# A change to a kernel

A Trainium2 kernel in raw Bass. Each change is traced through the code before it is run; then its result is given, and at the end why.

## The inputs

From the reference program:

~~~python
D_MODEL = 1024
BATCH = 1
SEQ = 512
DEPTH = 2
CHUNK = 64
N_MIXERS = 2
N_A = (DEPTH + 1) // 2
N_B = DEPTH // 2
N_HEADS_A = 16
HEAD_DIM_A = D_MODEL // N_HEADS_A
Q_BLOCK = 128
D_RNN = D_MODEL
N_BLOCKS_B = 8
BLOCK_B = D_RNN // N_BLOCKS_B
CONV_B = 4
LRU_C = 8.0
D_FF = 2816
CONV_F = 3
D_PLE = 256
LN_EPS = 1e-5
ALPHA = (2.0 * DEPTH) ** 0.25
BETA = (8.0 * DEPTH) ** -0.25
kernel_name = "fox_rglru_deepnorm_convffn_hybrid"
~~~

The reference program's inputs, by name, type and shape:

~~~text
x: float32 [1, 512, 1024]
p: float32 [2, 1, 512, 256]
a_w_in: float32 [1, 1024, 3088]
a_b_f: float32 [1, 16]
a_w_out: float32 [1, 1024, 1024]
b_w_in: float32 [1, 1024, 2048]
b_conv_w: float32 [1, 4, 1024]
b_conv_b: float32 [1, 1024]
b_w_a: float32 [1, 8, 128, 128]
b_b_a: float32 [1, 8, 128]
b_w_i: float32 [1, 8, 128, 128]
b_b_i: float32 [1, 8, 128]
b_lam: float32 [1, 1024]
b_w_out: float32 [1, 1024, 1024]
f_w_up: float32 [2, 1024, 5632]
f_conv_w: float32 [2, 3, 5632]
f_conv_b: float32 [2, 5632]
f_w_down: float32 [2, 2816, 1024]
ln1_g: float32 [2, 1024]
ln1_b: float32 [2, 1024]
ln2_g: float32 [2, 1024]
ln2_b: float32 [2, 1024]
ple_w: float32 [2, 256, 1024]
ple_gate_w: float32 [2, 1024, 1024]
ple_gate_b: float32 [2, 1024]
~~~

## The kernel

This version passes the check below. Parts that the changes do not touch are left out, as marked.

~~~python
from contextlib import ExitStack
import concourse.bass as bass
from concourse import mybir
F32 = mybir.dt.float32
F32R = mybir.dt.float32r
BF16 = mybir.dt.bfloat16
ALU = mybir.AluOpType
ACT = mybir.ActivationFunctionType
AX_X = mybir.AxisListType.X
P = 128
SEQ = 512
D_MODEL = 1024
DEPTH = 2
HEADS = 16
HEAD_DIM = D_MODEL // HEADS
# ... lines 16 to 19 left out
LN_EPS = 1e-5
ALPHA = (2.0 * DEPTH) ** 0.25
KT = D_MODEL // P
FT = D_FF // P
PAIRS = HEADS // 2
QT = SEQ // P
UNIT = KT * P
TOGETHER = 5
OUT_TOGETHER = (5, 7)
SHIFT_TILES = 3
SLOTS = 4
# ... lines 31 to 36 stand in the diff
def _columns():
    at = 0
    for layer in range(DEPTH):
        for name, n in (("ln1_g", KT), ("ln1_b", KT), ("ln2_g", KT), ("ln2_b", KT), ("gate_b", KT),
                        ("conv", 2 * FT * (CONV_F + 1))):
            COLS[name, layer] = at
            at += n
# ... lines 44 to 47 left out
N_COLS = _columns()
class Phase:
# ... lines 50 to 54 left out
    def fills(self, i, r):
        s = self.slots[r]
        return i * self.slots.count(s) + (self.filled[s] + self.slots[:r + 1].count(s))
# ... lines 58 to 61 left out
def plan():
    whole = [UNIT]
    down = [8 * P, 7 * P, 7 * P]
    want = [("qkv", [0, 1, 2], PAIRS, whole), ("out0", [0, 1, 2, 3], 2, whole),
            ("up0", [0, 1, 2, 3], 2 * FT // 4, whole), ("down0", [0, 1, 2] * 2, KT // 2, down),
            ("ple0", [0, 1], 1, whole), ("gate0", [2, 3, 0, 1], 2, whole),
            ("rg", [2, 3, 0, 1], 2 * KT // 4, whole), ("out1", [2, 3, 0, 1], 2, whole),
            ("up1", [2, 3, 0, 1], 2 * FT // 4, whole), ("down1", [2, 3, 0] * 2, KT // 2, down),
# ... lines 70 to 73 left out
        before, at = list(filled), first
# ... lines 75 to 83 left out
def hybrid_trunk_kernel(nc, xT, pT, w_square, w_down, w_forget, b_forget, w_lru, columns, outT):
    phases = plan()
    with ExitStack() as ctx:
        def sem(name):
            return ctx.enter_context(nc.semaphore(name))
# ... lines 89 to 92 left out
        def place(name, shape, dt, where=None):
            n = 4 if dt != BF16 else 2
            for k in shape[1:]:
                n *= k
            n = (n + 63) // 64 * 64
            where = at if where is None else where
            t = nc.alloc_sbuf_tensor_at(name, shape, dt, offset=where[0])
            where[0] += n
            assert where[0] <= start + size, name
            return t
        x = place("x", [P, KT, SEQ], F32)
        x_hi_at = at[0]
        x_hi = place("x_hi", [P, KT, SEQ], F32R)
        x_lo = place("x_lo", [P, KT, SEQ], F32R)
        stage = place("stage", [P, SLOTS, UNIT], F32)
        w_hi = place("w_hi", [P, SLOTS, UNIT], F32R)
        w_lo = place("w_lo", [P, SLOTS, UNIT], F32R)
        cols = place("cols", [P, N_COLS], F32)
        mean_of = place("mean_of", [P, P], F32)
        ident = place("ident", [P, P], F32)
        ident_bf = place("ident_bf", [P, P], BF16)
# ... lines 114 to 126 stand in the diff
        a = [tmp_at]
        p_hi = place("p_hi", [P, 2, SEQ], F32R, a)
        p_lo = place("p_lo", [P, 2, SEQ], F32R, a)
        shared = at[0]
        a = [shared]
        h_hi = place("h_hi", [P, FT, SEQ], F32R, a)
# ... lines 133 to 140 left out
        v_tok = place("v_tok", [P, QT, P], F32, a)
        tri = QT * (QT + 1) // 2 * P
# ... lines 143 to 167 left out
        banks = [ctx.enter_context(nc.psum_tensor(f"bank{n}", [P, SEQ], F32)) for n in range(8)]
        c_dram = nc.dram_tensor("forget_rows", (HEADS, SEQ), F32, kind="Internal").ap()
        unit_loaded = [sem(f"unit_loaded{s}") for s in range(SLOTS)]
        unit_split = sem("unit_split")
        unit_used = sem("unit_used")
        inputs_loaded = sem("inputs_loaded")
        consts_set = sem("consts_set")
        x_hi_ready, x_lo_ready = sem("x_hi_ready"), sem("x_lo_ready")
        mix_hi_ready, mix_lo_ready = sem("mix_hi_ready"), sem("mix_lo_ready")
        fg_done, fg_abs, fg_exp, fg_rows = sem("fg_done"), sem("fg_abs"), sem("fg_exp"), sem("fg_rows")
        fg_stored, row_loaded = sem("fg_stored"), sem("row_loaded")
        q_read, kv_read = sem("q_read"), sem("kv_read")
        vt_done, vt_read = sem("vt_done"), sem("vt_read")
        s_done, max_ready, exp_ready, probs_ready = (sem("s_done"), sem("max_ready"), sem("exp_ready"),
                                                     sem("probs_ready"))
# ... lines 183 to 193 stand in the diff
        p_loaded, p_hi_ready, p_lo_ready, gated, emb_added = (
            sem(n) for n in ("p_loaded", "p_hi_ready", "p_lo_ready", "gated", "emb_added"))
        lru_w_loaded = [sem(f"lru_w_loaded{n}") for n in range(2)]
        lam_exp, lam_abs = sem("lam_exp"), sem("lam_abs")
        rg_first, rg_conv, rg_gates, rg_sig, rg_sqrt, rg_gelu, rg_y = (
            sem(n) for n in ("rg_first", "rg_conv", "rg_gates", "rg_sig", "rg_sqrt", "rg_gelu", "rg_y"))
        rg_x_read, rg_g_read, emb_done = sem("rg_x_read"), sem("rg_g_read"), sem("emb_done")
        stored = sem("stored")
# ... lines 202 to 209 left out
        def _(sp):
            sp.dma_start(x[:], xT).then_inc(inputs_loaded, 16)
            sp.dma_start(cols[:], columns).then_inc(inputs_loaded, 16)
# ... lines 213 to 215 left out
            for name, ph in phases.items():
                base = square_first[0]
                n = len(ph.slots)
                with sp.Fori(0, ph.iters) as i:
                    for r, s in enumerate(ph.slots):
                        sp.wait_ge(unit_split, ph.slot_free(i, r))
                        w = ph.widths[r]
                        if name.startswith("down"):
                            c = tail(ph.widths, r)
                            src = w_down[bass.ds(i * (n // 3) + (int(name[-1]) * KT + r // 3), 1), :, c:c + w]
                        else:
                            src = w_square[bass.ds(i * n + (base + r), 1), :, :]
                        sp.dma_start(stage[:, s, 0:w],
                                     src.rearrange("a p n -> (a p) n")).then_inc(unit_loaded[s], 16)
# ... lines 230 to 234 left out
                if not name.startswith("down"):
                    square_first[0] += ph.iters * n
            for m in range(KT):
                sp.wait_ge(emb_added, 4 + KT + m + 1)
                sp.dma_start(outT[m], x[:, m, :]).then_inc(stored, 16)
            sp.wait_ge(stored, 16 * KT)
        @block.gpsimd
        def _(pool):
            pool.sem_inc(unit_split, SLOTS)
# ... lines 244 to 249 stand in the diff
            pool.drain()
            pool.memset(q_ext[HEAD_DIM:HEAD_DIM + 1, :, :], 1.0)
            pool.drain()
            for m in (ident, ident_bf):
                pool.affine_select(out=m[:], in_=m[:], compare_op=ALU.is_equal, fill=0.0, base=0,
                                   pattern=[[-1, P]], channel_multiplier=1)
# ... lines 256 to 258 left out
            pool.sem_inc(consts_set, 1)
            for ph in phases.values():
                with pool.Fori(0, ph.iters) as i:
                    for r, s in enumerate(ph.slots):
                        w = ph.widths[r]
                        pool.wait_ge(unit_loaded[s], ph.fills(i, r) * 16)
                        pool.wait_ge(unit_used, ph.slot_free(i, r))
                        pool.tensor_tensor(waiter[:], waiter[:], waiter[:], ALU.mult)
                        pool.drain()
                        pool.tensor_scalar(w_hi[:, s, 0:w], stage[:, s, 0:w], 1.0, 0.0, ALU.mult, ALU.add)
                        pool.drain()
                        pool.tensor_tensor(w_lo[:, s, 0:w], stage[:, s, 0:w], w_hi[:, s, 0:w].bitcast(F32),
                                           ALU.subtract).then_inc(unit_split, 1)
        @block.tensor
        def _(pe):
            pe.sem_inc(unit_used, SLOTS)
            def unit_ready(ph, i, r):
                pe.wait_ge(unit_split, ph.done(i, r))
# ... lines 277 to 280 left out
            def whole_tile(ph, i, r, bank, hi, lo, beside={}):
                unit_ready(ph, i, r)
                for k in range(KT):
                    if k - 1 in beside:
                        beside[k - 1]()
                    mm = three(banks[bank][:], ph.slots[r], k * P, hi[:, k, :], lo[:, k, :], k == 0, k == KT - 1)
                mm.then_inc(unit_used, 1)
# ... lines 288 to 299 stand in the diff
                mm = pe.matmul(banks[0][0:HEADS, :], wf[:, k, :], x[:, k, :], start=(k == 0), stop=(k == KT - 1))
            mm.then_inc(fg_done, 1)
            qkv = phases["qkv"]
            S_AT = [(3, 384), (4, 0), (3, 0), (2, 0)]
            def project(j, r, bank, beside={}):
                whole_tile(qkv, j, r, bank, x_hi, x_lo, beside)
            def scores(j, h):
# ... lines 307 to 311 left out
                for t in (3, 2, 0, 1):
                    bank, c = S_AT[t]
                    w = (t + 1) * P
                    pe.matmul(banks[bank][:, c:c + w], q_ext[0:HEAD_DIM + 1, h, t * P:(t + 1) * P],
                              k_ext[0:HEAD_DIM + 1, h, 0:w], start=True, stop=False, skip_group_check=True)
                    mm = pe.matmul(banks[bank][:, c + w - P:c + w], ident_bf[:], mask_bf[:], start=False,
                                   stop=True, skip_group_check=True)
                mm.then_inc(s_done, 1)
            PT_AT = [(5, 0), (6, 0), (5, 0), (5, 256)]
            def turn_probs(j, h, step):
# ... lines 322 to 324 left out
                for kt in ((0,), (1,), (2, 3))[step]:
                    bank, c = PT_AT[kt]
                    for t in range(kt, QT):
                        a0 = (t * (t + 1) // 2 + kt) * P
                        mm = pe.transpose(banks[bank][:, c + (t - kt) * P:c + (t - kt + 1) * P],
                                          probs[:, h, a0:a0 + P], ident[:])
                mm.then_inc(pt_done, 1)
            def sum_values(j, h, tiles):
                if h == 0 and tiles[0] == 0:
                    pe.wait_ge(vt_read, j + 1)
                for kt in tiles:
                    w, c0 = (QT - kt) * P, sum(QT - t for t in range(kt)) * P
                    pe.wait_ge(pt_read, j * 6 + (h * 3 + min(kt, 2) + 2))
                    mm = pe.matmul(banks[7][h * HEAD_DIM:(h + 1) * HEAD_DIM, kt * P:SEQ],
                                   v_tok[:, kt, h * HEAD_DIM:(h + 1) * HEAD_DIM], probs_t[:, c0:c0 + w],
                                   start=(kt == 0), stop=(kt == QT - 1), skip_group_check=True)
                if tiles[-1] == QT - 1:
                    mm.then_inc(pv_done, 1)
            def turn_values(j):
                pe.wait_ge(kv_read, j * 2 + 2)
                pe.wait_ge(o_read, j + 1)
                for t in range(QT):
                    mm = pe.transpose(banks[7][:, t * P:(t + 1) * P], v_chan[:, t * P:(t + 1) * P], ident[:])
                mm.then_inc(vt_done, 1)
            def head(j, h, at):
# ... lines 350 to 352 left out
                beside = {}
                for k, step in zip(at, steps):
                    beside.setdefault(k, []).append(step)
                return {k: (lambda todo=todo: [step() for step in todo]) for k, todo in beside.items()}
# ... lines 357 to 370 left out
            EARLY_OUT = [(k, r) for r in range(3) for k in range(KT - 1)]
            def early_out(r, beside):
                unit_ready(phases["out0"], 0, r)
                for k, _ in EARLY_OUT[:KT - 1]:
# ... lines 375 to 378 left out
                    if k in beside:
                        beside[k]()
            scores(PAIRS - 1, 0)
            pe.wait_ge(kv_read, PAIRS * 2)
            early_out(0, {TURN_AT: lambda: turn_values(PAIRS - 1)})
            scores(PAIRS - 1, 1)
# ... lines 385 to 391 stand in the diff
                    pe.wait_ge(tile_read[name], r + 1)
                steps = [(k, r) for k in range(together) for r in range(4)]
                steps += [(k, r) for r in range(4) for k in range(together, KT)]
                steps = [step for step in steps if step not in started]
                waited = set()
                for k, r in steps:
                    if k == 0 and bank_free is not None:
                        bank_free(r)
                    if k not in waited:
                        waited.add(k)
                        pe.wait_ge(ready, count + k + 1)
                    mm = three(banks[r][:], ph.slots[r], k * P, hi[:, k, :], lo[:, k, :], k == 0, k == KT - 1)
                    if k == KT - 1:
                        mm.then_inc(unit_used, 1)
                if between is not None:
                    between()
# ... lines 408 to 415 stand in the diff
                for part in range(3):
                    r = half * 3 + part
                    unit_ready(ph, i, r)
                    for c in range(ph.widths[r] // P):
                        if k >= FT - 4:
                            pe.wait_ge(h_lo_ready, layer * FT + 2 + k + 1)
                        mm = three(banks[half][:], ph.slots[r], c * P, h_hi[:, k, :], h_lo[:, k, :],
# ... lines 423 to 428 stand in the diff
                        down_tile(name, layer, i, half)
            def ple_tiles(name, layer, a, b):
                ph = phases[name]
                for m in range(a, b):
                    r, c = m // 4, m % 4
                    if c == 0:
                        unit_ready(ph, 0, r)
                    pe.wait_ge(p_lo_ready, (layer + 1) * 2)
                    if m >= 4:
                        pe.wait_ge(tile_read[name], m - 3)
                    for k in range(2):
                        mm = three(banks[2 + m % 4][:], ph.slots[r], (c * 2 + k) * P, p_hi[:, k, :], p_lo[:, k, :],
                                   k == 0, k == 1)
                    mm.then_inc(emb_done, 1)
                    if c == 3:
                        pe.wait_ge(emb_done, layer * KT + m + 1)
                        pe.sem_inc(unit_used, 1)
                if b == KT:
# ... lines 447 to 465 stand in the diff
            rest_of_layer(0)
            rg = phases["rg"]
            pe.sem_inc(rg_gates, 2)
            def rg_gate_products(i, half):
                pe.wait_ge(rg_conv, i * 2 + (half + 1))
                pe.wait_ge(lru_w_loaded[half], (i + 1) * 16)
# ... lines 472 to 475 left out
            def rg_round(i, first):
                for r in range(4):
# ... lines 478 to 482 left out
                    whole_tile(rg, i, r, r, next_hi, next_lo,
# ... lines 484 to 493 left out
        def _(dve):
            def log1p_twice(q, e, den, q2, acc):
                dve.tensor_scalar(den, e, 2.0, None, ALU.add)
                dve.drain()
                dve.reciprocal(q2, den)
                dve.drain()
                dve.tensor_tensor(q, e, q2, ALU.mult)
                dve.drain()
                dve.tensor_tensor(q2, q, q, ALU.mult)
                dve.drain()
                dve.tensor_scalar(acc, q2, LOG1P_TERMS[-1], None, ALU.mult)
                dve.drain()
                for c in LOG1P_TERMS[-2:0:-1]:
                    dve.scalar_tensor_tensor(acc, acc, c, q2, ALU.add, ALU.mult)
                    dve.drain()
                dve.scalar_tensor_tensor(acc, acc, LOG1P_TERMS[0], q, ALU.add, ALU.mult)
                dve.drain()
            def norm_tile(n, m):
                xm = x[:, m, :]
# ... lines 513 to 533 stand in the diff
                        dve.wait_ge(x_hi_ready, (x_round[0] * KT) + m)
                        dve.tensor_tensor(x_lo[:, m - 1, :], x[:, m - 1, :], x_hi[:, m - 1, :].bitcast(F32),
                                          ALU.subtract).then_inc(x_lo_ready, 1)
                    dve.drain()
                x_round[0] += 1
            x_round = [0]
            def residual_phase(name, n, per_round, units):
                ph = phases[name]
                def residual(i, r, add_from, add_to):
                    dve.wait_ge(unit_used, ph.done(i, (r + 1) * units - 1))
                    xm = x[:, bass.ds(i * per_round + r, 1), :].rearrange("p a n -> p (a n)") \
                        if not isinstance(i, int) else x[:, i * per_round + r, :]
                    dve.scalar_tensor_tensor(xm, xm, ALPHA, banks[r][:], ALU.mult,
                                             ALU.add).then_inc(tile_read[name], 1)
                    dve.drain()
                    if add_from is not None:
                        dve.tensor_tensor(add_to, add_from, xm, ALU.add)
                def add_square(m, first):
                    dve.wait_ge(square_done, n * KT + m + 1)
                    if first:
                        dve.tensor_copy(squares[:], dist[:, 0, :])
                    else:
                        dve.tensor_tensor(squares[:], squares[:], dist[:, m % 2, :], ALU.add)
                    dve.drain()
                tiles = [(m // per_round, m % per_round) for m in range(KT)]
                residual(*tiles[0], None, None)
                residual(*tiles[1], x[:, 0, :], part_total[:])
                residual(*tiles[2], part_total[:], part_total[:])
                dve.drain()
                dve.sem_inc(part_sum, 1)
# ... lines 564 to 579 stand in the diff
                dve.tensor_tensor(x_lo[:, m, :], x[:, m, :], x_hi[:, m, :].bitcast(F32),
                                  ALU.subtract).then_inc(x_lo_ready, 1)
            x_round[0] = 1
            dve.wait_ge(fg_done, 1)
            z, e, r0, r1 = (fg[:, n, :] for n in range(4))
            dve.tensor_scalar(z, banks[0][0:HEADS, :], bf[:, 0:1], None, ALU.add)
            dve.drain()
            dve.scalar_tensor_tensor(e, z, -1.0, z, ALU.mult, ALU.max).then_inc(fg_abs, 1)
            dve.wait_ge(fg_exp, 1)
            log1p_twice(r0, e, r1, r1, total[0:HEADS, :])
            dve.tensor_scalar(z, z, -1.0, 0.0, ALU.mult, ALU.max)
            dve.memset(r0, 1.0)
            dve.drain()
            dve.scalar_tensor_tensor(e, total[0:HEADS, :], 2.0, z, ALU.mult, ALU.add)
            dve.drain()
            dve.tensor_tensor_scan(r1, r0, e, 0.0, ALU.mult, ALU.add).then_inc(fg_rows, 1)
            def queries(j):
                dve.wait_ge(unit_used, phases["qkv"].done(j, 0))
                dve.wait_ge(s_done, j * 2)
                for h in range(2):
                    dve.tensor_scalar(q_ext[0:HEAD_DIM, h, :], banks[0][h * HEAD_DIM:(h + 1) * HEAD_DIM, :],
                                      HEAD_DIM ** -0.5, None, ALU.mult)
                dve.drain()
                dve.sem_inc(q_read, 1)
# ... lines 604 to 609 left out
            def normalise(j, h):
                dve.wait_ge(exp_ready, j * 8 + (h * 4 + 4))
                dve.reciprocal(stat[:, h, 8:12], stat[:, h, 4:8])
                dve.drain()
                for t in range(QT):
                    a0, w = t * (t + 1) // 2 * P, (t + 1) * P
                    nm = dve.tensor_scalar(probs[:, h, a0:a0 + w], probs[:, h, a0:a0 + w],
                                           stat[:, h, 8 + t:9 + t], None, ALU.mult)
                dve.drain()
                dve.sem_inc(probs_ready, 1)
            def mixed(j):
                dve.wait_ge(mix_hi_ready, j + 1)
                lo = mix_lo[:, bass.ds(j, 1), :].rearrange("p a n -> p (a n)")
                hi = mix_hi[:, bass.ds(j, 1), :].rearrange("p a n -> p (a n)")
                dve.tensor_tensor(lo, banks[7][:], hi.bitcast(F32), ALU.subtract)
                dve.drain()
                dve.sem_inc(mix_lo_ready, 1)
                dve.sem_inc(o_read, 1)
            dve.sem_inc(o_read, 1)
            dve.wait_ge(unit_used, phases["qkv"].done(0, 0))
            for h in range(2):
                dve.tensor_scalar(q_ext[0:HEAD_DIM, h, :], banks[0][h * HEAD_DIM:(h + 1) * HEAD_DIM, :],
                                  HEAD_DIM ** -0.5, None, ALU.mult)
            dve.drain()
            dve.sem_inc(q_read, 1)
# ... lines 635 to 647 left out
            def conv_ffn(layer):
                name = f"up{layer}"
                base = COLS["conv", layer]
                with dve.Fori(0, FT // 2) as i:
                    for half in range(2):
                        for part in (1, 0):
# ... lines 654 to 656 left out
                            dve.wait_ge(conv_first, layer * 2 * FT + i * 4 + (half * 2 + (2 - part)))
# ... lines 658 to 660 left out
                            dve.scalar_tensor_tensor(t[:, 2:SEQ], banks[r][:, 0:SEQ - 2], cols[:, bass.ds(c, 1)],
                                                     t[:, 2:SEQ], ALU.mult, ALU.add).then_inc(conv_done, 1)
                            dve.wait_ge(conv_done, layer * 2 * FT + i * 4 + (half * 2 + (2 - part)))
                        dve.sem_inc(tile_read[name], 2)
                        n = layer * FT + i * 2 + (half + 1)
                        dve.wait_ge(gelu_done, n)
                        dve.tensor_tensor(tmp[:, half * 2, :], tmp[:, half * 2, :], tmp[:, half * 2 + 1, :],
                                          ALU.mult).then_inc(h_ready, 1)
                        dve.wait_ge(h_hi_ready, n)
                        lo = h_lo[:, bass.ds(i * 2 + half, 1), :].rearrange("p a n -> p (a n)")
                        hi = h_hi[:, bass.ds(i * 2 + half, 1), :].rearrange("p a n -> p (a n)")
                        dve.tensor_tensor(lo, tmp[:, half * 2, :], hi.bitcast(F32), ALU.subtract)\
                            .then_inc(h_lo_ready, 1)
            def embed(layer):
                for k in range(2):
                    dve.wait_ge(p_hi_ready, layer * 2 + k + 1)
                    dve.tensor_tensor(p_lo[:, k, :], p_in[:, k, :], p_hi[:, k, :].bitcast(F32),
                                      ALU.subtract).then_inc(p_lo_ready, 1)
            def gate(layer):
                last = layer == DEPTH - 1
                with dve.Fori(0, 2) as i:
                    for r in range(4):
# ... lines 683 to 690 left out
                        if not last:
                            for m in next_tiles(r):
                                dve.wait_ge(x_hi_ready, i * 4 + (x_round[0] * KT + m + 1))
                                dve.tensor_tensor(one(next_lo, i * 4 + m), one(x, i * 4 + m),
                                                  one(next_hi, i * 4 + m).bitcast(F32),
                                                  ALU.subtract).then_inc(x_lo_ready, 1)
                x_round[0] += not last
            def rest_of_layer(layer):
                residual_phase(f"out{layer}", 2 * layer, 4, 1)
                dve.sem_inc(tile_read[f"up{layer}"], 4)
                layer_norm(2 * layer, layer, "ln1_g")
                dve.sem_inc(tile_read[f"down{layer}"], 2)
                conv_ffn(layer)
                embed(layer)
                residual_phase(f"down{layer}", 2 * layer + 1, 2, 3)
                layer_norm(2 * layer + 1, layer, "ln2_g")
# ... lines 707 to 710 left out
            dve.tensor_scalar(lz, cols[:, c:c + KT], -1.0, None, ALU.mult)
            dve.drain()
            dve.tensor_tensor(le, lz, cols[:, c:c + KT], ALU.max).then_inc(lam_abs, 1)
            dve.wait_ge(lam_exp, 1)
            log1p_twice(l0, le, l1, l1, l2)
            dve.tensor_scalar(lz, lz, 0.0, 4.0, ALU.max, ALU.mult)
            dve.drain()
            dve.scalar_tensor_tensor(lam4[:, 5, :], l2, 8.0, lz, ALU.mult, ALU.add)
            dve.drain()
            dve.tensor_scalar(lz, lam4[:, 5, :], -2.0, None, ALU.mult).then_inc(lam_abs, 1)
            dve.sem_inc(h_lo_ready, 2)
            dve.sem_inc(emb_added, 4)
            for layer in range(DEPTH):
                dve.sem_inc(tile_read[f"out{layer}"], 4)
            rest_of_layer(0)
            dve.sem_inc(rg_x_read, 2)
            def rg_convolve(i, half):
                c = (i * 2 + half) * (CONV_B + 1) + COLS["rg_conv"]
                dve.wait_ge(rg_first, i * 2 + (half + 1))
                for lag in range(1, CONV_B):
                    dve.scalar_tensor_tensor(conv_x[:, half, lag:SEQ], banks[half][:, 0:SEQ - lag],
                                             cols[:, bass.ds(c + (CONV_B - 1 - lag), 1)],
                                             conv_x[:, half, lag:SEQ], ALU.mult, ALU.add)
                    dve.drain()
                dve.sem_inc(rg_x_read, 1)
                dve.sem_inc(rg_conv, 1)
            def rg_input(i, half):
                dve.wait_ge(rg_sig, i * 2 + (half + 3))
                dve.tensor_tensor(gate_i[:, half, :], gate_i[:, half, :], conv_x[:, half, :], ALU.mult)
            def rg_scan(i, half):
                dve.wait_ge(rg_sqrt, i * 2 + (half + 1))
                dve.scalar_tensor_tensor(drive[:], decay[:, half, :], 1.0, half_t[:, half, :], ALU.add, ALU.mult)
                dve.drain()
                dve.tensor_tensor(drive[:], drive[:], gate_i[:, half, :], ALU.mult)
                dve.drain()
                dve.tensor_tensor_scan(state[:, half, :], decay[:, half, :], drive[:], 0.0, ALU.mult, ALU.add)
                dve.drain()
            def rg_output(i, half):
                dve.wait_ge(rg_gelu, i * 2 + (half + 1))
                dve.tensor_tensor(state[:, half, :], state[:, half, :], gelu_g[:, half, :],
                                  ALU.mult).then_inc(rg_y, 1)
            def rg_low(i, half):
                dve.wait_ge(mix_hi_ready, i * 2 + (half + 1 + KT))
                m = i * 2 + half
                dve.tensor_tensor(one(mix_lo, m), state[:, half, :], one(mix_hi, m).bitcast(F32),
                                  ALU.subtract).then_inc(mix_lo_ready, 1)
# ... lines 757 to 762 left out
        def _(act):
            x_round = [0]
            def norm_squares(n):
                act.wait_ge(shift_done, n + 1)
                act.copy(shift[:], banks[6][:]).then_inc(shift_ready, 1)
                for m in range(KT):
                    act.wait_ge(dist_ready, n * KT + m + 1)
# ... lines 770 to 782 stand in the diff
            for m in range(KT):
                act.copy(x_hi[:, m, :], x[:, m, :]).then_inc(x_hi_ready, 1)
            act.wait_ge(fg_abs, 1)
            act.activation(fg[:, 1, :], fg[:, 1, :], ACT.Exp, scale=-1.0).then_inc(fg_exp, 1)
            act.wait_ge(fg_rows, 1)
            act.dma_start(c_dram, fg[:, 3, :]).then_inc(fg_stored, 16)
            act.wait_ge(fg_stored, 16)
            def keys(j, scored):
# ... lines 791 to 795 left out
                for h in range(2):
                    act.copy(k_ext[0:HEAD_DIM, h, :], banks[1][h * HEAD_DIM:(h + 1) * HEAD_DIM, :])
                act.drain()
                act.sem_inc(kv_read, 1)
            def values(j, turned):
# ... lines 801 to 803 left out
                act.copy(v_chan[:], banks[0][:]).then_inc(kv_read, 1)
            def token_values(j):
                act.wait_ge(vt_done, j + 1)
                act.copy(v_tok[:].rearrange("p t c -> p (t c)"), banks[7][:]).then_inc(vt_read, 1)
            def exponentials(j, h, weighed):
                if weighed:
                    act.wait_ge(pt_done, j * 6 - (3 - h * 3))
                for n, (t, (bank, c)) in enumerate(((3, (2, 0)), (2, (3, 0)), (0, (3, 384)), (1, (4, 0)))):
                    act.wait_ge(max_ready, j * 8 + (h * 4 + max(n + 1, 3 if n in (1, 2) else 0)))
                    a0, w = t * (t + 1) // 2 * P, (t + 1) * P
                    act.activation(probs[:, h, a0:a0 + w], banks[bank][:, c:c + w], ACT.Exp,
                                   bias=stat[:, h, t:t + 1], accum_out=stat[:, h, 4 + t:5 + t])
                    act.drain()
                    act.sem_inc(exp_ready, 1)
            def turned_probs(j, h, weighed):
                for step, (bank, a0, w) in enumerate(((5, 0, 512), (6, 512, 384), (5, 896, 384))):
# ... lines 820 to 822 left out
                    act.copy(probs_t[:, a0:a0 + w], banks[bank][:, 0:w]).then_inc(pt_read, 1)
            def outputs(j):
                act.wait_ge(pv_done, j * 2 + 2)
                act.copy(mix_hi[:, bass.ds(j, 1), :].rearrange("p a n -> p (a n)"), banks[7][:])\
# ... lines 827 to 838 left out
            act.sem_inc(pt_read, 1)
# ... lines 840 to 845 left out
            def conv_ffn(layer):
                name = f"up{layer}"
                base = COLS["conv", layer]
                with act.Fori(0, FT // 2) as i:
                    for half in range(2):
                        act.wait_ge(unit_used, phases[name].done(i, half * 2 + 1))
                        act.wait_ge(h_lo_ready, i * 2 + (layer * FT + half + 1))
                        for part in (1, 0):
                            r = half * 2 + part
                            c = (i * 4 + r) * (CONV_F + 1) + base
                            act.activation(tmp[:, r, :], banks[r][:], ACT.Identity, bias=cols[:, bass.ds(c + 3, 1)],
                                           scale=cols[:, bass.ds(c + 2, 1)]).then_inc(conv_first, 1)
# ... lines 858 to 861 left out
                        act.copy(h_hi[:, bass.ds(i * 2 + half, 1), :].rearrange("p a n -> p (a n)"),
                                 tmp[:, half * 2, :]).then_inc(h_hi_ready, 1)
            def embedding_input(layer):
# ... lines 865 to 868 left out
                for k in range(2):
                    act.copy(p_hi[:, k, :], p_in[:, k, :]).then_inc(p_hi_ready, 1)
            def embedding(layer, a, b):
                for m in range(a, b):
                    act.wait_ge(emb_done, layer * KT + m + 1)
                    act.copy(emb[:, m, :], banks[2 + m % 4][:]).then_inc(tile_read[f"ple{layer}"], 1)
            def gate(layer):
                name = f"gate{layer}"
                with act.Fori(0, 2) as i:
                    for r in range(4):
                        act.wait_ge(unit_used, phases[name].done(i, r))
                        act.wait_ge(emb_added, i * 4 + (layer * KT + r + 1))
                        act.activation(tmp[:, r, :], banks[r][:], ACT.Sigmoid,
                                       bias=cols[:, bass.ds(i * 4 + (COLS["gate_b", layer] + r), 1)])\
                            .then_inc(gated, 1)
                        act.drain()
                        act.sem_inc(tile_read[name], 1)
                        if layer < DEPTH - 1:
                            for m in next_tiles(r):
                                act.wait_ge(emb_added, i * 4 + (4 + layer * KT + m + 1))
                                act.copy(one(next_hi, i * 4 + m), one(x, i * 4 + m)).then_inc(x_hi_ready, 1)
            def rest_of_layer(layer):
                norm_squares(2 * layer)
                layer_norm(2 * layer, layer, "ln1_b")
                conv_ffn(layer)
                embedding_input(layer)
                norm_squares(2 * layer + 1)
                embedding(layer, 0, 4)
                act.sem_inc(tile_read[f"gate{layer}"], 4)
                layer_norm(2 * layer + 1, layer, "ln2_b", lambda m: embedding(layer, KT // 2 + m, KT // 2 + m + 1))
                gate(layer)
            act.wait_ge(lam_abs, 1)
            act.activation(lam4[:, 1, :], lam4[:, 1, :], ACT.Exp, scale=-1.0).then_inc(lam_exp, 1)
            rest_of_layer(0)
            act.wait_ge(lam_abs, 2)
            act.sem_inc(rg_sig, 2)
            act.sem_inc(rg_g_read, 2)
            rg = phases["rg"]
            def col(c):
                return cols[:, c:c + 1] if isinstance(c, int) else cols[:, bass.ds(c, 1)]
            def rg_blocks(i, reused):
                if reused:
                    act.wait_ge(rg_y, i * 2)
                for half in range(2):
                    c = (i * 2 + half) * (CONV_B + 1) + COLS["rg_conv"]
                    act.wait_ge(unit_used, rg.done(i, half))
                    act.activation(conv_x[:, half, :], banks[half][:], ACT.Identity, bias=col(c + CONV_B),
                                   scale=col(c + (CONV_B - 1))).then_inc(rg_first, 1)
                for half in range(2):
                    m = i * 2 + half
                    act.wait_ge(rg_gates, m + 3)
                    act.activation(gate_r[:, half, :], banks[4 + half * 2][:], ACT.Sigmoid,
                                   bias=col(m + COLS["rg_ba"]))
                    act.activation(gate_i[:, half, :], banks[5 + half * 2][:], ACT.Sigmoid,
                                   bias=col(m + COLS["rg_bi"]))
                    act.drain()
                    act.sem_inc(rg_sig, 1)
# ... lines 926 to 930 left out
                for half in range(2):
                    act.activation(half_t[:, half, :], half_t[:, half, :], ACT.Sqrt).then_inc(rg_sqrt, 1)
                for half in range(2):
# ... lines 934 to 936 left out
                    act.sem_inc(rg_g_read, 1)
                for half in range(2):
                    act.wait_ge(rg_y, i * 2 + (half + 1))
                    act.copy(one(mix_hi, i * 2 + half), state[:, half, :]).then_inc(mix_hi_ready, 1)
# ... lines 941 to 949 left out
def kernel(**inputs):
# ... lines 951 to 955 left out
    q, k, v = (_tiles(w_in[:, n * D_MODEL:(n + 1) * D_MODEL]) for n in range(3))
    square = [t for j in range(PAIRS) for t in (q[j], k[j], v[j])] + list(_tiles(g["a_w_out"][0]))
    def rest(layer):
        up = _tiles(g["f_w_up"][layer])
        out = [up[half * FT + j] for j in range(FT) for half in range(2)]
        ple = _tiles(g["ple_w"][layer])
        out += [np.concatenate([ple[4 * n + c] for c in range(4)], axis=1) for n in range(2)]
# ... lines 963 to 965 left out
    square += [rg[part * KT + 2 * i + half] for i in range(KT // 2) for part in range(2) for half in range(2)]
    square += list(_tiles(g["b_w_out"][0])) + rest(1)
    columns = []
    for layer in range(DEPTH):
        for name in ("ln1_g", "ln1_b", "ln2_g", "ln2_b", "ple_gate_b"):
# ... lines 971 to 995 left out
~~~

## The check

Each version is built for the chip and then run in the instruction-level simulator with its race detector on. The run must end, and the outputs must be finite and agree with the reference within bounds. A version can fail by a data race, a semaphore race, a deadlock, NaN or inf, wrong values, a read of memory that it has not written, or a refusal by the build. The simulator fills memory that was never written with NaN and refuses most reads of bytes that still belong to an earlier tile. The race detector takes semaphore waits and drains, with what follows from them, as order. Queue order serves between TensorE's matmuls and transposes, except in the row-tile case below; on another engine it does not order a compute instruction's write after an earlier compute instruction's read, whatever the distance. It also counts as data races, when nothing orders them, two engines on one PSUM bank and 32-partition quadrant, reads included; two matmuls from different row tiles of one tiling mode into one bank and quadrant; and two Pool instructions in which different Q7 cores both read or both write the same 16 partitions, the cores being counted from each operand's start partition. A wait on an engine's compute instruction covers its earlier compute instructions. Most reads of SBUF or PSUM bytes last written under another tensor's name are refused, padding included.

## Change 1, to the kernel above

~~~diff
--- before.py
+++ after.py
@@ -31,6 +31,8 @@
 TURN_AT = 2
 FIRST_AT = (1, 1, 4, 5, 6)
 SECOND_AT = (0, 0, 2, 3, 4)
+PARTS_AT = 5
+PLE_AT = (0, 1, 3)
 MASKED = -3.0e38
 LOG1P_TERMS = [1.0 / (2 * n + 1) for n in range(9)]
 COLS = {}
@@ -114,13 +116,14 @@
         mask_bf = place("mask_bf", [P, P], BF16)
         waiter = place("waiter", [P, 1], F32)
         lam4 = place("lam4", [P, 6, KT], F32)
+        less_shift = place("less_shift", [P, 1], F32)
+        norm_stat = place("norm_stat", [P, 2 * QT], F32)
         shift_of = place("shift_of", [P, P], F32)
         part_total = place("part_total", [P, SEQ], F32)
         squares = part_total
         shift = place("shift", [P, SEQ], F32)
         dist = place("dist", [P, 2, SEQ], F32)
         total = place("total", [P, SEQ], F32)
-        spread = total
         tmp_at = at[0]
         tmp = place("tmp", [P, 4, SEQ], F32)
         p_in = place("p_in", [P, 2, SEQ], F32, [x_hi_at])
@@ -183,11 +186,12 @@
         pt_done, pt_read, pv_done = sem("pt_done"), sem("pt_read"), sem("pv_done")
         o_read = sem("o_read")
         tile_read = {n: sem(f"{n}_read") for n in phases if n not in ("qkv", "rg")}
-        sum_ready, mean_done, var_done, var_ready, dev_ready, scaled, part_sum, shift_done = (
-            sem(n) for n in ("sum_ready", "mean_done", "var_done", "var_ready", "dev_ready", "scaled",
-                             "part_sum", "shift_done"))
-        shift_ready = sem("shift_ready")
-        dist_ready, square_done, square_ready = sem("dist_ready"), sem("square_done"), sem("square_ready")
+        part_sum, shift_done, shift_ready, parts_ready, sum_ready, mean_done, var_done, var_ready = (
+            sem(n) for n in ("part_sum", "shift_done", "shift_ready", "parts_ready", "sum_ready", "mean_done",
+                             "var_done", "var_ready"))
+        dev_ready, diag_ready, spread_done, scaled = (
+            sem(n) for n in ("dev_ready", "diag_ready", "spread_done", "scaled"))
+        dist_ready, square_done = sem("dist_ready"), sem("square_done")
         x_ready, conv_first, conv_done, gelu_done, h_ready, h_hi_ready, h_lo_ready = (
             sem(n) for n in ("x_ready", "conv_first", "conv_done", "gelu_done", "h_ready", "h_hi_ready",
                              "h_lo_ready"))
@@ -244,6 +248,7 @@
             pool.memset(waiter[:], 0.0)
             pool.memset(shift_of[:], 1.0 / (SHIFT_TILES * P))
             pool.memset(mean_of[:], 1.0 / D_MODEL)
+            pool.memset(less_shift[:], -1.0 / P)
             pool.memset(ident[:], 1.0)
             pool.memset(ident_bf[:], 1.0)
             pool.memset(mask_bf[:], 0.0)
@@ -288,12 +293,30 @@
             def norm_shift(n):
                 pe.wait_ge(part_sum, n + 1)
                 pe.matmul(banks[6][:], shift_of[:], part_total[:], start=True, stop=True).then_inc(shift_done, 1)
+            def token_sums(c, src, weights, start, stop):
+                for t in range(QT):
+                    mm = pe.matmul(banks[6][:, c + t:c + t + 1], src[:, t * P:(t + 1) * P], weights,
+                                   start=start, stop=stop, skip_group_check=True)
+                return mm
+            def norm_parts(n):
+                pe.wait_ge(parts_ready, n + 1)
+                pe.matmul(banks[7][:], mean_of[:], total[:], start=True, stop=False)
+                token_sums(0, shift, less_shift[:], True, False)
+                token_sums(0, total, mean_of[:, 0:1], False, False)
+                token_sums(QT, squares, mean_of[:, 0:1], True, False)
             def norm_mean(n):
                 pe.wait_ge(sum_ready, n + 1)
-                pe.matmul(banks[7][:], mean_of[:], total[:], start=True, stop=True).then_inc(mean_done, 1)
+                pe.matmul(banks[7][:], mean_of[:], x[:, KT - 1, :], start=False, stop=True).then_inc(mean_done, 1)
+                token_sums(0, x[:, KT - 1, :], mean_of[:, 0:1], False, True)
             def norm_square(n):
-                pe.wait_ge(square_ready, n + 1)
-                pe.matmul(banks[6][:], mean_of[:], squares[:], start=True, stop=True).then_inc(var_done, 1)
+                pe.wait_ge(square_done, (n + 1) * KT)
+                token_sums(QT, dist[:, (KT - 1) % 2, :], mean_of[:, 0:1], False, True).then_inc(var_done, 1)
+            def norm_spread(n):
+                for t in range(QT):
+                    pe.wait_ge(diag_ready, n * QT + t + 1)
+                    mm = pe.matmul(banks[6][:, t * P:(t + 1) * P], mean_of[:], dist[:, 0, t * P:(t + 1) * P],
+                                   start=True, stop=True, skip_group_check=True)
+                mm.then_inc(spread_done, 1)
             pe.wait_ge(inputs_loaded, 64)
             pe.wait_ge(consts_set, 1)
             for k in range(KT):
@@ -385,7 +408,8 @@
             early_out(1, head(PAIRS - 1, 0, FIRST_AT))
             pe.wait_ge(exp_ready, PAIRS * 8)
             early_out(2, head(PAIRS - 1, 1, SECOND_AT))
-            def square_phase(name, hi, lo, ready, count, together, between=None, bank_free=None, started=()):
+            def square_phase(name, hi, lo, ready, count, together, between=None, bank_free=None, started=(),
+                             beside_last={}):
                 ph = phases[name]
                 for r in range(4):
                     unit_ready(ph, 0, r)
@@ -408,8 +432,8 @@
                 with pe.Fori(1, ph.iters) as i:
                     for r in range(4):
                         pe.wait_ge(tile_read[name], i * 4 + (r + 1))
-                        whole_tile(ph, i, r, r, hi, lo)
-            def down_tile(name, layer, i, half):
+                        whole_tile(ph, i, r, r, hi, lo, beside_last if r == 3 else {})
+            def down_tile(name, layer, i, half, beside=None):
                 ph = phases[name]
                 pe.wait_ge(tile_read[name], i * 2 + (half + 1))
                 k = 0
@@ -423,6 +447,8 @@
                                    k == 0, k == FT - 1)
                         k += 1
                     mm.then_inc(unit_used, 1)
+                    if part == 1 and beside is not None:
+                        beside()
             def down_rounds(name, layer, a, b):
                 with pe.Fori(a, b) as i:
                     for half in range(2):
@@ -447,19 +473,25 @@
                     pe.wait_ge(tile_read[name], KT - 2)
             def rest_of_layer(layer):
                 square_phase(f"out{layer}", mix_hi, mix_lo, mix_lo_ready, layer * KT,
-                             OUT_TOGETHER[layer], lambda: norm_shift(2 * layer), rg_bank_free if layer else None, () if layer else EARLY_OUT)
+                             OUT_TOGETHER[layer], lambda: norm_shift(2 * layer), rg_bank_free if layer else None, () if layer else EARLY_OUT,
+                             {PARTS_AT: lambda: norm_parts(2 * layer)})
                 norm_mean(2 * layer)
                 norm_square(2 * layer)
+                norm_spread(2 * layer)
                 square_phase(f"up{layer}", x_hi, x_lo, x_lo_ready, (layer * 3 + 1) * KT, TOGETHER)
                 pe.wait_ge(tile_read[f"up{layer}"], 4 + 2 * FT - 2)
                 down_rounds(f"down{layer}", layer, 0, KT // 4)
                 norm_shift(2 * layer + 1)
-                down_rounds(f"down{layer}", layer, KT // 4, KT // 2)
-                ple_tiles(f"ple{layer}", layer, 0, 1)
+                down_rounds(f"down{layer}", layer, KT // 4, KT // 2 - 1)
+                down_tile(f"down{layer}", layer, KT // 2 - 1, 0)
+                down_tile(f"down{layer}", layer, KT // 2 - 1, 1, lambda: norm_parts(2 * layer + 1))
+                ple_tiles(f"ple{layer}", layer, 0, PLE_AT[0])
                 norm_mean(2 * layer + 1)
-                ple_tiles(f"ple{layer}", layer, 1, 3)
+                ple_tiles(f"ple{layer}", layer, PLE_AT[0], PLE_AT[1])
                 norm_square(2 * layer + 1)
-                ple_tiles(f"ple{layer}", layer, 3, KT)
+                ple_tiles(f"ple{layer}", layer, PLE_AT[1], PLE_AT[2])
+                norm_spread(2 * layer + 1)
+                ple_tiles(f"ple{layer}", layer, PLE_AT[2], KT)
                 square_phase(f"gate{layer}", x_hi, x_lo, x_lo_ready, (layer * 3 + 2) * KT, TOGETHER)
             def rg_bank_free(r):
                 pe.wait_ge((rg_x_read, rg_g_read)[r // 2], KT + 1 + r % 2)
@@ -513,21 +545,26 @@
                 dve.tensor_tensor(dist[:, m % 2, :], xm, shift[:], ALU.subtract).then_inc(dist_ready, 1)
             def layer_norm(n, layer, g):
                 dve.wait_ge(mean_done, n + 1)
-                dve.tensor_tensor(dist[:, 0, :], banks[7][:], shift[:], ALU.subtract)
-                dve.drain()
-                dve.tensor_tensor(dist[:, 0, :], dist[:, 0, :], dist[:, 0, :], ALU.mult)
-                dve.drain()
+                dve.tensor_tensor(x[:, 0, :], x[:, 0, :], banks[7][:], ALU.subtract)
                 dve.wait_ge(var_done, n + 1)
-                dve.tensor_tensor(spread[:], banks[6][:], dist[:, 0, :], ALU.subtract).then_inc(var_ready, 1)
-                dve.tensor_tensor(x[:, 0, :], x[:, 0, :], banks[7][:], ALU.subtract)
+                dve.tensor_copy(norm_stat[:, 0:QT], banks[6][:, 0:QT])
+                dve.drain()
+                dve.tensor_tensor(norm_stat[:, 0:QT], banks[6][:, 0:QT], norm_stat[:, 0:QT], ALU.mult)
+                dve.drain()
+                dve.tensor_tensor(norm_stat[:, QT:2 * QT], banks[6][:, QT:2 * QT], norm_stat[:, 0:QT],
+                                  ALU.subtract).then_inc(var_ready, 1)
                 dve.wait_ge(dev_ready, n + 1)
-                dve.reciprocal(spread[:], spread[:])
-                dve.drain()
+                dve.reciprocal(norm_stat[:, 0:QT], norm_stat[:, QT:2 * QT])
+                dve.drain()
+                for t in range(QT):
+                    dve.tensor_scalar(dist[:, 0, t * P:(t + 1) * P], ident[:], norm_stat[:, t:t + 1],
+                                      float(D_MODEL), ALU.mult, ALU.mult).then_inc(diag_ready, 1)
+                dve.wait_ge(spread_done, n + 1)
                 for m in range(KT + 1):
                     if m < KT:
                         c = COLS[g, layer] + m
-                        dve.scalar_tensor_tensor(x[:, m, :], x[:, m, :], cols[:, c:c + 1], spread[:], ALU.mult,
-                                                 ALU.mult).then_inc(scaled, 1)
+                        dve.scalar_tensor_tensor(x[:, m, :], x[:, m, :], cols[:, c:c + 1], banks[6][:],
+                                                 ALU.mult, ALU.mult).then_inc(scaled, 1)
                     if m < KT - 1:
                         dve.tensor_tensor(x[:, m + 1, :], x[:, m + 1, :], banks[7][:], ALU.subtract)
                     if m > 0:
@@ -564,16 +601,16 @@
                 residual(*tiles[3], part_total[:], total[:])
                 dve.wait_ge(shift_ready, n + 1)
                 for m in range(KT):
-                    if m >= 4:
+                    if m == KT - 1:
+                        add_square(m - 1, False)
+                        dve.sem_inc(parts_ready, 1)
+                        residual(*tiles[m], None, None)
+                        dve.sem_inc(sum_ready, 1)
+                    elif m >= 4:
                         residual(*tiles[m], total[:], total[:])
-                    if m == KT - 1:
-                        dve.drain()
-                        dve.sem_inc(sum_ready, 1)
                     norm_tile(n, m)
-                    if m > 0:
+                    if 0 < m < KT - 1:
                         add_square(m - 1, m == 1)
-                add_square(KT - 1, False)
-                dve.sem_inc(square_ready, 1)
             dve.wait_ge(inputs_loaded, 64)
             for m in range(KT):
                 dve.wait_ge(x_hi_ready, m + 1)
@@ -770,13 +807,14 @@
                     act.activation(dist[:, m % 2, :], dist[:, m % 2, :], ACT.Square).then_inc(square_done, 1)
             def layer_norm(n, layer, b, beside=None):
                 act.wait_ge(var_ready, n + 1)
-                act.activation(spread[:], spread[:], ACT.Sqrt, bias=LN_EPS).then_inc(dev_ready, 1)
+                act.activation(norm_stat[:, QT:2 * QT], norm_stat[:, QT:2 * QT], ACT.Sqrt,
+                               bias=LN_EPS).then_inc(dev_ready, 1)
                 for m in range(KT):
                     c = COLS[b, layer] + m
                     act.wait_ge(scaled, n * KT + m + 1)
-                    act.activation(x[:, m, :], x[:, m, :], ACT.Identity, bias=cols[:, c:c + 1])
-                    act.drain()
-                    act.copy(x_hi[:, m, :], x[:, m, :]).then_inc(x_hi_ready, 1)
+                    act.activation(x_hi[:, m, :], x[:, m, :], ACT.Identity, bias=cols[:, c:c + 1])
+                    act.activation(x[:, m, :], x[:, m, :], ACT.Identity,
+                                   bias=cols[:, c:c + 1]).then_inc(x_hi_ready, 1)
                     if beside is not None and m < KT // 2:
                         beside(m)
             act.wait_ge(inputs_loaded, 64)
~~~

### Trace

1. The hunks in order.
- Constants: PARTS_AT = 5 and PLE_AT = (0, 1, 3) appear.
- SBUF: `less_shift` [P,1] and `norm_stat` [P,8] appear; the alias `spread` goes.
- Semaphores: parts_ready, diag_ready and spread_done are added; square_ready goes.
- Pool: `less_shift` is set to -1/128.
- PE norm: `token_sums` writes single columns of bank 6, norm_parts opens groups in banks 6 and 7, norm_mean and norm_square add the last tile, norm_spread fills bank 6.
- PE phases: `beside_last`, `beside` in down_tile, and a new order of ple tiles.
- DVE layer_norm: per-token statistics in `norm_stat`, diagonals in `dist[:, 0, :]`, scaling from bank 6.
- DVE residual_phase: the last tile leaves `total` and `squares`.
- ACT layer_norm: Sqrt on `norm_stat`; x_hi and x come from two Identity activations, the drain between them gone.

2. Space and first writers. Each new buffer rounds to 64 bytes per partition, 128 in all. `less_shift` is written by Pool before `pool.sem_inc(consts_set, 1)`; PE waits for consts_set. A drain follows the memsets in the printed lines. `norm_stat[:, 0:4]` is written by tensor_copy and 4:8 by the subtraction before ACT reads them. No unwritten read is found here.

3. Can parts_ready deadlock? In out0, i = 1, r = 3, norm_parts runs from `beside[k - 1]()` at k = 6. DVE needs residuals of m = 4, 5, 6, whose units r = 0..2 finished earlier on PE, and the Squares through m = 6 on ACT. None needs tile 7. In down0, i = 3, half 1, it runs after part 1 and needs only m = 6, the preceding half. Then sum_ready needs unit 7, which PE finishes before norm_mean. With PLE_AT[0] = 0 the first ple_tiles call has an empty range. Both orders progress.

4. Are norm_parts' sources complete? At m = 7, `add_square(m - 1, False)` waits square_done >= 8n+7, adds dist[:, 0] and drains; then parts_ready rises. `total` was last written at m = 6 and is covered by that drain. `shift` was written by ACT with shift_ready, for which DVE waited. For norm_mean, `residual(*tiles[7], None, None)` drains before sum_ready. For norm_square, ACT's square_done reaches 8(n+1), and (KT-1)%2 = 1 picks the right dist half. Sources are ordered.

5. Bank 6 between PE and DVE in layer_norm. DVE reads columns 0..7 after var_done; its last such read carries var_ready, ACT answers with dev_ready, and only then does DVE issue diagonals with diag_ready, t = 0..3 giving 4n+1..4n+4. PE writes 128 columns per diagonal; DVE reads the bank again after spread_done. The in-between DVE work on dist[:, 0] is SBUF only. No bank overlap with PE.
`dist[:, 0]` was read by ACT's m = 6 Square; square_done was waited for. PE's x[:, 7] reads end before var_done, and DVE alters x[:, 7] later. These close.

6. Written-bits of bank 6. norm_parts issues `token_sums(0, shift, less_shift[:], True, False)`. Four matmuls, each with start=True: t = 0 clears the bank's bits and sets column 0; t = 1 clears them all and sets column 1; after t = 3 only column 3 is marked. The Trainium skill (PSUM) states that first_mm clears the whole 2 KiB bank over the written quadrants. The following `total` sums with start False overwrite columns 0, 1, 2 and add on 3.
Then `token_sums(QT, squares, ..., True, False)` clears again four times and leaves only column 7 marked. norm_mean's x[:, 7] sums overwrite columns 0..3, so each holds only 1/1024 of the last tile's sum, without shift or the other seven tiles. norm_square overwrites columns 4, 5, 6 and adds on 7. Variance for tokens 0..383 is thus about one eighth of the true one. Because the wrong mean term is small against the last tile's squares, the root normally stays finite, and the scale is about 2.8 times too large. `skip_group_check=True` silences a check and changes no bits. This is a certain value fault.

7. Bank 7: one start=True matmul on `total`, one start=False on x[:, 7], with nothing else in bank 7 between. The mean there is right.

8. The ACT pair. The new lines are
`act.activation(x_hi[:, m, :], x[:, m, :], ACT.Identity, bias=...)` and then
`act.activation(x[:, m, :], x[:, m, :], ACT.Identity, bias=...).then_inc(x_hi_ready, 1)`.
The first reads x[:, m, :], the second writes the same 2048 bytes per partition. Question: does anything order that write after the read? For m = 0 the preceding wait is scaled >= 8n+1, before both. No drain, wait or increment stands between them. The first carries no semaphore. The same holds at m = 3 and m = 7; `beside(m)` comes after both. The check's terms say that on an engine other than TensorE queue order does not order a write after an earlier read. The old order wrote x, drained, then read it for x_hi; the new one turns this into write-after-read with the drain removed.

9. Does the kernel elsewhere close such pairs by other means? In DVE's residual_phase, `squares` overwrites part_total after residual 3 read it, but norm_tile's dist_ready and ACT's square_done come back through a wait. In ACT conv_ffn, tmp is rewritten after the h_hi copy read it, and h_lo_ready, which follows h_hi_ready, closes it. The ACT pair in step 8 has no such chain.

10. DVE's new reads beside it: `tensor_copy` into norm_stat is drained, the product is drained, and the reciprocal overwrites columns 0..3 only after dev_ready. Those close. x_hi_ready on the second activation covers the first for PE and DVE readers.

11. Forecast. Two faults stand: the unordered read and write of x[:, m, :] on ScalarE, present in the first layer_norm on every schedule, and the cleared bits in bank 6, which spoil values. The race is reached while running, before outputs are compared, so a data race should be reported first, with wrong values as the runner-up.

Verdict before the run: it fails with a data race (chance of passing: 3 in 100).

### Result

The version deadlocked.

~~~text
DeadlockException: Deadlock detected!
simulate(): machine quiescent with 36 timeline(s) still parked — deadlock:
  core 0 I-2697: parked on SemWait { wait: SyncWait { sync_type: semaphore, id: 149, ant_name: Some("diag_ready"), wait_mode: sem_ge_imm, wait_value: Some(5), wait_reg: None }, receive_overhead_ns: 29 }
  core 0 I-5081: parked on SemWait { wait: SyncWait { sync_type: semaphore, id: 148, ant_name: Some("dev_ready"), wait_mode: sem_ge_imm, wait_value: Some(2), wait_reg: None }, receive_overhead_ns: 7 }
  core 0 I-6252: parked on SemWait { wait: SyncWait { sync_type: semaphore, id: 179, ant_name: Some("emb_done"), wait_mode: sem_ge_imm, wait_value: Some(4), wait_reg: None }, receive_overhead_ns: 8 }
[cut]
~~~

## Trying a fix

The cut message shows three waits. I-2697 is PE in `norm_spread(1)`, diag_ready >= 1*4+0+1 = 5. I-5081 is VectorE in `layer_norm(1)`, dev_ready >= 2. I-6252 is ScalarE in `embedding(0, 0, 4)`, emb_done >= 4, tile m = 3. `PLE_AT = (0, 1, 3)` puts the spread after tiles 0 to 2, so emb_done stops at 3. ScalarE cannot reach the Sqrt that raises dev_ready, VectorE makes no diagonal, and PE never issues tile 3. The change's third entry set this off, in both layers. Four tiles must precede the spread; entry 4 supplies them and leaves ScalarE's order alone. The patch also mends steps 6 and 8 of the trace: one start=True per opening of bank 6, and a drain between the activations that read and rewrite x.

~~~diff
--- before.py
+++ after.py
@@ -33,5 +33,5 @@
 SECOND_AT = (0, 0, 2, 3, 4)
 PARTS_AT = 5
-PLE_AT = (0, 1, 3)
+PLE_AT = (0, 1, 4)
 MASKED = -3.0e38
 LOG1P_TERMS = [1.0 / (2 * n + 1) for n in range(9)]
@@ -297,5 +297,5 @@
                 for t in range(QT):
                     mm = pe.matmul(banks[6][:, c + t:c + t + 1], src[:, t * P:(t + 1) * P], weights,
-                                   start=start, stop=stop, skip_group_check=True)
+                                   start=start and t == 0, stop=stop, skip_group_check=True)
                 return mm
             def norm_parts(n):
@@ -304,5 +304,5 @@
                 token_sums(0, shift, less_shift[:], True, False)
                 token_sums(0, total, mean_of[:, 0:1], False, False)
-                token_sums(QT, squares, mean_of[:, 0:1], True, False)
+                token_sums(QT, squares, mean_of[:, 0:1], False, False)
             def norm_mean(n):
                 pe.wait_ge(sum_ready, n + 1)
@@ -814,4 +814,5 @@
                     act.wait_ge(scaled, n * KT + m + 1)
                     act.activation(x_hi[:, m, :], x[:, m, :], ACT.Identity, bias=cols[:, c:c + 1])
+                    act.drain()
                     act.activation(x[:, m, :], x[:, m, :], ACT.Identity,
                                    bias=cols[:, c:c + 1]).then_inc(x_hi_ready, 1)
~~~

Tile 3 uses bank 5 and waits on nothing the spread supplies, so emb_done reaches 4 and the cycle opens; tiles 4 to 7 follow the spread, as ScalarE expects. The first shift sum clears bank 6 once, the other seven columns overwrite on clear bits, and later sums add. The drain orders the rewrite of x after its read. The remaining risk is a start=False group that the check refuses, or a hidden race; both look small. Chance of passing: 84 in 100.

The patched version passed the check.

The patched version passed, though it was not run on a chip. It holds entry 4, the bank 6 hunks and the drain together, and the cycle is cured. No run tested the bank 6 hunks or the drain alone, so no run proves the need for either. The spread now stands behind tile 3. ScalarE's `embedding(layer, 0, 4)` was another place to mend.

## Why change 1 failed

The deciding rule comes from the code: each stream meets its waits in program order, and no other increment can fill these. Before the change the same ScalarE line was safe, because PE reached tile 3 after norm_square, which needed the Squares and the VectorE sums but not the Sqrt.

The second fault rests on the rule for the written-bits (the Trainium skill, PSUM): where groups on different columns are open at once in one bank and quadrant, a later clearing flag wipes the bits of the earlier ones. One way out is to set the flag only on the first matmul issued there; the later groups then find their columns' bits clear and overwrite. The four `start=True` matmuls of `norm_spread` are sound, since nothing accumulates on their columns.

A chip would very likely hang too (not run): the Trainium skill (Debugging Trainium Hangs) lists unsatisfiable semaphore waits as a cause of hangs.

The trace in hindsight. Step 3 tested only parts_ready and sum_ready, then wrote "Both orders progress". Step 5 wrote "ACT answers with dev_ready" without walking ACT's queue at n = 1. No step set `embedding(layer, 0, 4)`, printed in ACT's rest_of_layer, against `norm_spread` placed after tile 2.

Step 11 counted two faults, left out the cycle, and was wrong that a data race would be reported first. The pair in step 8, on which it rested, was not the first failure. The run passed through the first layer_norm, with both activations and no drain, and ended in a deadlock instead. The patched version has the drain, so its pass does not say whether the check needed it. Neither run settles anything about a chip.

Step 6 named a real second fault: repeated `start=True` clears bank 6's bits. The patched version does not have it, since `start=start and t == 0` and `False` for squares leave one clear. That fault's effect on values was not run to an output.

To carry over. When a change makes PE wait for a new result in the middle of a run of tiles, walk every engine's queue up to the instruction that yields that result, and compare each wait's value with the tiles issued before PE's new wait. Do this for each call site, as the layer_norm without tiles beside it can be free of the cycle.
